# A change to a kernel

A Trainium2 kernel in raw Bass. Each change is traced through the code before it is run; then its result is given, and at the end why.

## The inputs

From the reference program:

~~~python
D_MODEL = 1024
BATCH = 1
SEQ = 256
DEPTH = 1
NSA_HEADS = 8
NSA_KV_GROUPS = 2
NSA_HPG = NSA_HEADS // NSA_KV_GROUPS
NSA_HEAD_DIM = 64
CMP_LEN = 32
CMP_STRIDE = 16
CMP_HIDDEN = 256
SEL_BLOCK = 64
SEL_TOP_N = 16
N_LOCAL_SEL = 2
WINDOW = 512
Q_BLOCK = 128
RET_HEADS = 4
RET_QK_DIM = 128
RET_V_DIM = 256
RET_CHUNK = 128
ROPE_BASE = 10000.0
REL_BUCKETS = 32
REL_MAX_DIST = 128
N_GROUPS = 4
EXPERTS_PER_GROUP = 8
N_EXPERTS = N_GROUPS * EXPERTS_PER_GROUP
EXPERT_TOP_K = 2
EXPERT_FF = 256
EPS = 1e-6
NSA_Q_W = NSA_HEADS * NSA_HEAD_DIM
NSA_KV_W = NSA_KV_GROUPS * NSA_HEAD_DIM
RET_QK_W = RET_HEADS * RET_QK_DIM
RET_V_W = RET_HEADS * RET_V_DIM
SPLITS = (NSA_Q_W, 6 * NSA_KV_W, 3 * NSA_HEADS, RET_QK_W, RET_QK_W, RET_V_W, RET_V_W, D_MODEL, D_MODEL)
IN_PROJ_W = NSA_Q_W + 6 * NSA_KV_W + 3 * NSA_HEADS + 2 * RET_QK_W + 2 * RET_V_W + 2 * D_MODEL
kernel_name = 'hybrid_nsa_retention_hmoe_block'
_drawn_inputs = setup_inputs
def setup_inputs(seed: int = 0) -> dict:
    key = jax.random.key(seed)
    ks = jax.random.split(key, 24)
    f32 = jnp.float32
    def nrm(k, shape, scale):
        return jax.random.normal(k, shape, f32) * scale
    D = D_MODEL
    return {
        'x': nrm(ks[0], (BATCH, SEQ, D), 1.0),
        'rel_bias': nrm(ks[1], (REL_BUCKETS, NSA_HEADS), 0.5),
        'norm_mix': 1.0 + nrm(ks[2], (DEPTH, D), 0.01),
        'w_in': nrm(ks[3], (DEPTH, D, IN_PROJ_W), D ** -0.5),
        'cmp_pos_k': nrm(ks[4], (DEPTH, CMP_LEN, NSA_HEAD_DIM), 0.1),
        'cmp_k_w1': nrm(ks[5], (DEPTH, CMP_LEN * NSA_HEAD_DIM, CMP_HIDDEN), (CMP_LEN * NSA_HEAD_DIM) ** -0.5),
        'cmp_k_w2': nrm(ks[6], (DEPTH, CMP_HIDDEN, NSA_HEAD_DIM), CMP_HIDDEN ** -0.5),
        'cmp_pos_v': nrm(ks[7], (DEPTH, CMP_LEN, NSA_HEAD_DIM), 0.1),
        'cmp_v_w1': nrm(ks[8], (DEPTH, CMP_LEN * NSA_HEAD_DIM, CMP_HIDDEN), (CMP_LEN * NSA_HEAD_DIM) ** -0.5),
        'cmp_v_w2': nrm(ks[9], (DEPTH, CMP_HIDDEN, NSA_HEAD_DIM), CMP_HIDDEN ** -0.5),
        'ret_norm': 1.0 + nrm(ks[10], (DEPTH, RET_V_W), 0.01),
        'w_nsa_up': nrm(ks[11], (DEPTH, NSA_Q_W, D), NSA_Q_W ** -0.5),
        'w_ret_up': nrm(ks[12], (DEPTH, RET_V_W, D), RET_V_W ** -0.5),
        'w_out': nrm(ks[13], (DEPTH, D, D), D ** -0.5),
        'norm_ffn': 1.0 + nrm(ks[14], (DEPTH, D), 0.01),
        'w_router_group': nrm(ks[15], (DEPTH, D, N_GROUPS), D ** -0.5),
        'b_router_group': nrm(ks[16], (DEPTH, N_GROUPS), 0.01),
        'w_router_expert': nrm(ks[17], (DEPTH, D, N_EXPERTS), D ** -0.5),
        'b_router_expert': nrm(ks[18], (DEPTH, N_EXPERTS), 0.01),
        'moe_w_gate': nrm(ks[19], (DEPTH, N_EXPERTS, D, EXPERT_FF), D ** -0.5),
        'moe_w_up': nrm(ks[20], (DEPTH, N_EXPERTS, D, EXPERT_FF), D ** -0.5),
        'moe_w_down': nrm(ks[21], (DEPTH, N_EXPERTS, EXPERT_FF, D), EXPERT_FF ** -0.5),
        'norm_final': 1.0 + nrm(ks[22], (D,), 0.01),
    }
def setup_inputs(seed=0):
    import zlib
    import numpy as np
    out = dict(_drawn_inputs(seed))
    spreads = {}
    factors = {'norm_mix': 3.205,
     'cmp_pos_k': 23.311,
     'ret_norm': 37.26,
     'b_router_group': 40.152,
     'b_router_expert': 32.336,
     'norm_final': 180.055,
     'cmp_pos_v': 63.527,
     'norm_ffn': 8.0}
    for name, (base, spread) in spreads.items():
        noise = np.random.default_rng([zlib.crc32(name.encode()), seed]).standard_normal(out[name].shape)
        drawn = base * np.exp(spread * noise) if base else spread * noise
        out[name] = jnp.asarray(drawn.astype(out[name].dtype))
    for name, factor in factors.items():
        out[name] = (out[name] * factor).astype(out[name].dtype)
    return out
~~~

## The kernel

This version passes the check below. Parts that the changes do not touch are left out, as marked.

~~~python
from contextlib import ExitStack
import numpy as np
import concourse.bass as bass
from concourse import mybir
F32 = mybir.dt.float32
U32 = mybir.dt.uint32
ALU = mybir.AluOpType
ACT = mybir.ActivationFunctionType
AX = mybir.AxisListType.X
P = 128
D, S = 1024, 256
KT = D // P
TT = S // P
HEADS, GROUPS, HD = 8, 2, 64
# ... lines 15 to 20 left out
NG, EPG, NE, FF = 4, 8, 32, 256
# ... lines 22 to 24 left out
NB = NE // BE
ROUNDS = S // C
NVEC = 3 * KT + CMP_LEN
# ... lines 28 to 30 left out
SLOT = KT * 512
# ... lines 32 to 41 left out
def shape_tables():
# ... lines 43 to 48 left out
    ident = np.eye(P, dtype=np.float32)
# ... lines 50 to 63 left out
    io = np.broadcast_to(np.arange(NE, dtype=np.float32), (P, NE))
    tri = (np.arange(P)[:, None] < np.arange(P)[None, :]).astype(np.float32) + np.float32(MEMBER) * np.eye(P, dtype=np.float32)
    fold = np.tile(np.eye(C, dtype=np.float32), (P // C, 1))
    packed = np.concatenate([ident, mc, hm, io, rot, dec, tri, fold, io + np.float32(MEMBER)], 1)
    return dict(buckets=buckets, packed=np.ascontiguousarray(packed))
C_ID = 0
# ... lines 70 to 72 left out
C_ROT = C_IO + NE
# ... lines 74 to 78 left out
BLOCKS = ["qr", "kv0", "kv1", "q", "kr", "w1k", "w1v", "vr0", "vr1", "gr0", "gr1",
          "ga0", "ga1", "gb0", "gb1", "upn", "upr0", "upr1", "out0"]
JOBS = (["qr0", "R", "qr1", "btab"]
        + ["kvcT", "ksT", "vs", "kwT", "vwg", "qT0", "qT1"]
        + ["S0.0", "S0.1", "S1.0", "S1.1", "kr0", "kr1", "S0.2", "S0.3", "S1.2", "S1.3", "hpk", "vrX", "hpv", "hidk"]
        + ["PT0.0", "PT0.1", "vrV", "hidv", "PT1.0", "PT1.1", "vrZ", "vrW", "PT2.0", "PT2.1", "PT3.0", "PT3.1", "cmpkv", ("ScT", 0), "Sc"]
        + ["S0.4", "S0.5", "S1.4", "S1.5", "grX", "grV", "S0.6", "S0.7", "S1.6", "S1.7", "grZ", "PcT", "PV0", "PV1", None]
        + ["PT4.0", "PT4.1", "PT5.0", "PT5.1", "grW", None, None, None, "PV2"]
        + ["PT6.0", "PT6.1", "PT7.0", "PT7.1", "gaX", "gaV", "PV3", "ST0", "ST1", "ST2", "ST3", "gaZ", "gaW", "Y00", "Y01"]
# ... lines 88 to 100 stand in the diff
SEG_BANK0 = dict(first=len(BATCH_C) % 4, body=0, last=0)
SEG_N = {s: [sum((i + SEG_BANK0[s]) % 4 == b for i in range(len(js))) for b in range(4)] for s, js in SEG.items()}
ROUND_N = [SEG_N["first"][b] + (NB - 1) * SEG_N["body"][b] + SEG_N["last"][b] for b in range(4)]
NBANK = 8
PLACE = {}
# ... lines 106 to 120 left out
BLOCK_COLS = {b: 280 * KT if b == "kv1" else 512 * KT for b in BLOCKS + ["out1"]}
DENSE = {b: (sum(list(BLOCK_COLS.values())[:i]), n) for i, (b, n) in enumerate(BLOCK_COLS.items())}
LAST_USE = dict(kv0="vs", kv1="vwg", q="qT1", qr="qr1", kr="kr1", w1k="hpk", w1v="hpv", vr0="vrW", vr1="vrW",
                gr0="grW", gr1="grW", ga0="gaW", ga1="gaW", gb0="gbW", gb1="gbW")
def build(nc, a, out):
    with ExitStack() as ctx:
        def sb(name, shape, dt=F32):
            return ctx.enter_context(nc.sbuf_tensor(name, shape, dt))
        def sem(name):
            return ctx.enter_context(nc.semaphore(name))
        bank = [ctx.enter_context(nc.psum_tensor(f"bank{i}", [P, 512], F32)) for i in range(NBANK)]
# ... lines 132 to 135 left out
        def is_full(job):
            b, n = PLACE[job]
            return full[b], n + 1
        def is_emptied(job):
            b, n = PLACE[job]
            return emptied[b], n + 1
# ... lines 142 to 149 left out
        hT = pair_a[:, 0:2048].rearrange("p (k t) -> p k t", k=KT)
# ... lines 151 to 156 left out
        def early_small(rows, *shape):
            n = int(np.prod(shape))
            v = early[0:rows, early_at[0]:early_at[0] + n]
# ... lines 160 to 166 left out
        Tb_all = sb("Tb", [P, KT + HEADS * S])
        Tb = Tb_all[:, KT:KT + HEADS * S]
        norm_cols = Tb_all[:, 0:KT]
# ... lines 170 to 200 left out
        st = sb("st", [P, 256])
        mneg = early_small(P, TT, HEADS, 2)
        mx = early_small(P, TT, HEADS, 2)
        sums = early_small(P, TT, HEADS, 2)
        coef = early_small(P, TT, HEADS, 2)
        wr = sb("wr", [P, KT, NG + NE])
        rbias = sb("rbias", [P, NG + NE])
        comb = sb("comb", [P, TT, NE])
        comb1 = sb("member", [P, TT, NE])
        ones = sb("ones", [P, P])
        posm = sb("posm", [P, TT, NE])
        selection = sb("selection", [P, 768])
        nround = sb("nround", [P, 16])
# ... lines 214 to 219 stand in the diff
        ident = cst[:, C_ID:C_ID + P]
        maskc = cst[:, C_MC:C_MC + TT * NC16].rearrange("p (t c) -> p t c", t=TT)
        headmask = cst[:, C_HM:C_HM + HEADS]
        tri = cst[:, C_TRI:C_TRI + P]
        fold = cst[:, C_FOLD:C_FOLD + C]
        iota = cst[:, C_IO:C_IO + NE]
# ... lines 226 to 230 left out
        yrT = Tb[:, :].rearrange("p (k t) -> p k t", k=KT)
# ... lines 232 to 239 left out
        m0 = nsa[:, 0:3072]
        hg = m0[:, 0:1024].rearrange("p (k s) -> p k s", k=KT)
        hid_e = wr[:, :, :].rearrange("p k n -> p (k n)")[:, 0:FF]
        selG = selection[:, 0:256].rearrange("p (t e s) -> p t e s", t=TT, e=BE)
# ... lines 244 to 249 stand in the diff
        h2T = nsa[:, 0:1024].rearrange("p (k t) -> p k t", k=KT)
        xe = Tb[:, :].rearrange("p (t d) -> p t d", t=TT)
        final = pair_a[:, 0:2048].rearrange("p (t d) -> p t d", t=TT)
        squared = pair_a[:, 2048:4096].rearrange("p (t d) -> p t d", t=TT)
        xw = Tb[:, :].rearrange("p (k t) -> p k t", k=KT)
# ... lines 255 to 257 left out
        s_cst, s_cst2, s_relone, s_vec, s_tab, s_small, s_rw, s_nf = (sem(n) for n in
# ... lines 259 to 278 left out
        s_mrg = sem("merged_ready")
        s_rm, s_ra, s_re = sem("router_maxima"), sem("router_args"), sem("router_exps")
        s_gu = [sem(f"gate_up_loaded{i}") for i in range(7)]
        s_dw_once = sem("first_down_half_loaded")
        s_dw = [[sem(f"down_half{h}_loaded{i}") for i in range(n)] for h, n in enumerate((11, 10))]
# ... lines 284 to 290 stand in the diff
        s_hch = sem("expert_vector_chain")
        s_P1, s_P6, s_P7 = sem("first_product"), sem("sixth_product"), sem("seventh_product")
        s_P1_kept, s_P6_read, s_P7_read = sem("first_product_kept"), sem("sixth_product_read"), sem("seventh_product_read")
        s_T1, s_T2, s_T3, s_T4 = (sem(f"weight_sum{i}") for i in range(1, 5))
        s_swished = sem("gate_quarter_swished")
# ... lines 296 to 301 left out
        def slot(block):
            if block == "out1":
# ... lines 304 to 306 left out
        def loaded(block):
            if block == "out1":
# ... lines 309 to 313 left out
        def cols(block, n):
            return slot(block)[:, 0:KT * n].rearrange("p (k n) -> p k n", k=KT)
# ... lines 316 to 334 left out
        def piece_ready(piece):
            return is_emptied(piece)
# ... lines 337 to 349 left out
        def loads_before(homes, home, r, once=0):
            return len(range(home + once, NE, homes)) + (r - 1) * NB
# ... lines 352 to 387 left out
        def _(sp):
            def load(bi):
                b = BLOCKS[bi]
                if bi >= NSLOT:
                    sp.wait_ge(*is_full(LAST_USE[BLOCKS[bi - NSLOT]]))
                sp.dma_start(slot(b)[:, 0:DENSE[b][1]], dense(b)).then_inc(loaded(b)[0], 16)
            for i, ks in enumerate(FIRST):
# ... lines 395 to 397 left out
                w = slice(KT + ks[0] * S if i else 0, KT + (ks[-1] + 1) * S)
                sp.dma_start(Tb_all[:, w], a["xT"][:, w]).then_inc(s_xT[i], 16)
            sp.dma_start(cst[:, 0:C_MC], a["packed"][:, 0:C_MC]).then_inc(s_cst, 16)
# ... lines 401 to 405 left out
            def expert(v, j, e):
                return v[j:NE - BE + j + 1][bass.ds(e, 1)].rearrange("e p n -> (e p) n")
# ... lines 408 to 413 left out
            def gu_half(e, k):
                w = slice(k * 2 * D, (k + 1) * 2 * D)
# ... lines 416 to 426 left out
            sp.wait_ge(*is_full("PV3"))
            first_dw(2)
            first_dw(8)
            sp.wait_ge(*is_full("Y11"))
            first_dw(3)
            sp.wait_ge(s_y, TT)
            sp.dma_start(slot("out1"), dense("out1")).then_inc(s_out1, 16)
            load(BLOCKS.index("upr1"))
            load(BLOCKS.index("out0"))
# ... lines 436 to 439 left out
            sp.wait_ge(*is_full("yrT3"))
            first_gu(0)
            vec(nffn, a["norm_ffn"][0], s_nffn)
            sp.wait_ge(*is_full("unW"))
# ... lines 444 to 450 left out
            sp.wait_ge(*is_full("urW"))
# ... lines 452 to 454 left out
            sp.wait_ge(*is_full("mT10"))
            sp.wait_ge(*is_full("mT11"))
            first_dw(10, (0,))
            sp.wait_ge(*is_full("out1"))
            first_dw(9, (0,))
            sp.wait_ge(*is_full("out2"))
# ... lines 461 to 463 left out
            sp.wait_ge(*is_full("out3"))
            gu_half(5, 0)
            sp.wait_ge(*is_full("out4"))
# ... lines 467 to 481 left out
            def reload_dw(b):
                for h in range(2):
                    sp.wait_ge(*step_full("body", f"O{h}.c", 0, b - 2))
                    last = (b - 2) * BE + NDW[h]
                    first, end = min(last, (NB - 1) * BE if b == NB - 1 else NE), min(last + BE, (NB - 1) * BE if b < NB - 1 else NE)
                    for e in range(max(first, NDW[h] + DOWN_ONCE[h]), end):
                        round_dw(h, e)
            def first_round():
# ... lines 490 to 494 left out
                for b in range(3, NB):
                    for j in range(BE - 1 if b == NB - 1 else BE):
                        reload_gu(b * BE + j)
                    if b == NB - 1:
                        e = NE - 1
                        sp.wait_ge(*piece_used(0, (e - NGU) // BE, (e - NGU) % BE))
                        home, source = GU[e % NGU].rearrange("p k j n -> p (k j n)"), expert(gate_up_v, BE - 1, NE - BE)
# ... lines 502 to 530 left out
        def _(pool):
            pool.memset(st[:, 250:251], -0.5).then_inc(s_ms, 1)
            pool.memset(ones[:, :], 1.0).then_inc(s_ones, 1)
            pool.wait_ge(s_ms, 1)
            def rstd(n, col):
                pool.wait_ge(s_rs, n)
                pool.tensor_tensor(st[:, col + 32:col + 34], st[:, col:col + 2],
                                   st[:, 250:251].broadcast_to((P, 2)), ALU.pow).then_inc(s_rstd, 1)
            pool.memset(relb[:, :], 1.0).then_inc(s_relone, 1)
            pool.memset(X[:, :, :, :], 0.0)
# ... lines 541 to 547 stand in the diff
            pool.wait_ge(*is_emptied("kvcT"))
            pool.wait_ge(s_vec, 16)
            for i in range(2):
                for g in range(GROUPS):
                    win = X[:, i, g, :].rearrange("p (c u two) -> p u c two", u=8, two=2)
                    for hi in range(2):
                        ins = pool.tensor_tensor(Xb[:, i, 8 * hi:8 * hi + 8, g, 0:NCMP], win[:, :, hi:hi + NCMP, 0],
                                                 vecT[:, 24 + 16 * i + 8 * hi:32 + 16 * i + 8 * hi].unsqueeze(2).broadcast_to((P, 8, NCMP)), ALU.add)
# ... lines 556 to 561 left out
            pool.wait_ge(*is_emptied("hidk"))
            pool.wait_ge(*is_emptied("hidv"))
            link(pool.tensor_tensor(hid2[:, :], hid[:, :], hid[:, :], ALU.mult))
            link(pool.tensor_scalar(hid2[:, :], hid2[:, :], 0.044715, 1.0, ALU.mult, ALU.add))
            pool.tensor_tensor(hid2[:, :], hid2[:, :], hid[:, :], ALU.mult).then_inc(s_garg, 1)
            pool.wait_ge(s_th, 1)
            link(pool.tensor_scalar(hid2[:, :], hid2[:, :], 1.0, 1.0, ALU.mult, ALU.add))
# ... lines 569 to 581 left out
            def router_rstd(t):
                pool.wait_ge(s_rs, 6 + t)
                pool.tensor_tensor(st[:, 36 + t:37 + t], st[:, 4 + t:5 + t], st[:, 250:251], ALU.pow).then_inc(s_rstd, 1)
            pool.wait_ge(s_nffn, 16)
            weighted("out0")
            weighted("out1")
            router_rstd(0)
            weighted("out2")
            weighted("out3")
            weighted("out4")
            router_rstd(1)
            for t in range(TT):
                pool.wait_ge(s_rs, 8 + t)
                pool.tensor_tensor(st[:, 38 + t:39 + t], st[:, 6 + t:7 + t], st[:, 250:251], ALU.pow).then_inc(s_rstd, 1)
        @block.tensor
        def _(pe):
            def begin(job):
                b, n = PLACE[job]
                if n > 0:
                    pe.wait_ge(emptied[b], n)
                return bank[b]
            def done(job, ins):
                ins.then_inc(full[PLACE[job][0]], 1)
            def have(*jobs):
                for j in jobs:
                    pe.wait_ge(*is_emptied(j))
            def mm(o, l, r, s, e):
                return nc.tensor.matmul(o, l, r, start=s, stop=e)
            def features(job, block, c0s, n=512):
                o = begin(job)
                pe.wait_ge(*loaded(block))
                for i, c0 in enumerate(c0s):
                    for k in range(KT):
                        ins = mm(o[:, i * S:(i + 1) * S], cols(block, n)[:, k, c0:c0 + P], hT[:, k, :], k == 0, k == KT - 1)
                done(job, ins)
            def tokens(job, block, ts, c0, w, n=512, h=hT):
                o = begin(job)
                pe.wait_ge(*loaded(block))
                for i, t in enumerate(ts):
                    for k in range(KT):
                        ins = mm(o[:, i * w:(i + 1) * w], h[:, k, t * P:(t + 1) * P], cols(block, n)[:, k, c0:c0 + w],
                                 k == 0, k == KT - 1)
# ... lines 624 to 629 left out
            def transposes(job, srcs):
                o = begin(job)
                for i, s in enumerate(srcs):
                    ins = nc.tensor.transpose(o[:, i * P:(i + 1) * P], s, ident)
                done(job, ins)
            def scores(t, pr):
# ... lines 636 to 638 left out
                for b in range(2):
                    for i in range(2):
                        rows = slice(i * HD, (i + 1) * HD)
                        ins = mm(os[i][:, b * S:b * S + w], qT[rows, pr, t * P:(t + 1) * P],
                                 Kd[rows, pr // 2, b * S:b * S + w], True, True)
# ... lines 644 to 651 left out
            def attend(pr):
                j = f"PV{pr}"
                have(*[f"PT{2 * pr + i}.{b}" for i in range(2) for b in range(2)])
# ... lines 655 to 667 left out
            def attend_blocks():
                have("PcT")
                for pr in range(PAIRS):
                    j, rows = f"PV{pr}", slice(pr * 2 * NC16, (pr + 1) * 2 * NC16)
                    o = begin(j) if pr >= 2 else ps(j)
                    ins = accumulate(o[:, 0:S], Vc[rows, 2 * pr:2 * pr + 2, :].rearrange("p h d -> p (h d)"), PcT[rows, :], pr >= 2, pr < 2)
# ... lines 674 to 677 left out
            for i in range(WARM):
                mm(o1[:, 0:P], ones[:, :], ones[:, :], True, True)
            def raw_queries(k):
                pe.wait_ge(s_xw, k + 1)
                for i, o in enumerate((o0, o1)):
                    for j in range(2):
                        h = 2 * i + j
                        ins = nc.tensor.matmul(o[:, j * S:(j + 1) * S], cols("qr", 512)[:, k, h * P:(h + 1) * P], xw[:, k, :],
                                               start=k == 0 and j == 0, stop=k == KT - 1, skip_group_check=True)
                    if k == KT - 1:
                        done(f"qr{i}", ins)
            for i, ks in enumerate(FIRST):
                pe.wait_ge(s_first[i], 16)
                for k in ks:
                    if k < KT - 1:
# ... lines 693 to 695 left out
            for t in range(TT):
                pe.wait_ge(s_diag, t + 1)
                ins = mm(o[:, t * P:(t + 1) * P], ones[:, :], diag[:, t * P:(t + 1) * P], True, True)
            done("R", ins)
            raw_queries(KT - 1)
# ... lines 701 to 831 left out
            for h in range(RH):
                o = begin(f"ST{h}")
                mm(o[:, 0:S], qkT[:, 1, h, 0:P], qkT[:, 0, h, :], True, True)
                done(f"ST{h}", mm(o[:, S:384], qkT[:, 1, h, P:S], qkT[:, 0, h, P:S], True, True))
# ... lines 836 to 843 left out
            def retain(t, hp):
                j = f"Y{t}{hp}"
                o = begin(j)
                for i in range(2):
                    h = 2 * hp + i
                    oo = o[:, i * RV:(i + 1) * RV]
                    ins = mm(oo, STs[:, h, t * P:(t + 1) * P], vr[:, 0, h * RV:(h + 1) * RV], True, t == 0)
                    if t == 1:
                        ins = mm(oo, STs[:, h, S:384], vr[:, 1, h * RV:(h + 1) * RV], False, True)
                done(j, ins)
            have(*[f"ST{h}" for h in range(RH)])
            have("vrX", "vrW")
# ... lines 856 to 885 left out
            have(*[f"PV{i}" for i in range(4)])
# ... lines 887 to 911 left out
            have(*[f"yrT{i}" for i in range(4)])
# ... lines 913 to 927 left out
            uW = begin("urW")
# ... lines 929 to 942 left out
            def output(o, t, kh, c0, c1):
                if c0 < 512:
                    w = cols("out0", 512)[:, 4 * kh:4 * kh + 4, c0:c1]
                    return product(o[:, 0:c1 - c0], mergedT[t][kh], w, kh == 0, kh == 1)
                w = slot("out1").rearrange("p (a k n) -> p k a n", a=2, k=KT)[:, 4 * kh:4 * kh + 4]
# ... lines 948 to 950 left out
            o0 = begin("out0")
            have("mT00")
            pe.wait_ge(*loaded("out0"))
# ... lines 954 to 956 left out
            done("urW", product(uW[:, :], r22, u21, False, True))
            merged_transposes(1, 1, 3)
            have("mT01")
            done("out0", output(o0, 0, 1, 0, 512))
            o1 = begin("out1")
            pe.wait_ge(*loaded("out1"))
# ... lines 963 to 968 left out
                transposes(j, [x[:, t, k * P:(k + 1) * P] for k in range(k0, k1)])
            def route(t, ks):
                o = begin(f"route{t}") if ks[0] == 0 else ps(f"route{t}")
                for k in ks:
# ... lines 973 to 978 stand in the diff
                    pe.wait_ge(s_member, 1)
                    mm(o[:, 0:NE], ones[:, :], comb1[:, 0, :], True, False)
                pe.wait_ge(s_M, t + 1)
                for i in range(2):
                    ins = mm(o[:, 0:NE], tri, onehot[:, t, i, :], i == 0 and t == 0, i == 1)
                done(f"pos{t}", ins)
            def counts():
                o = begin("counts")
                pe.wait_ge(s_member, 2)
                for t in range(TT):
                    ins = mm(o[:, 0:NE], ones[:, :], comb1[:, t, :], t == 0, t == 1)
                done("counts", ins)
            stream_transposes("x2T00")
            done("out1", output(o1, 0, 1, 512, D))
            o2 = begin("out2")
            have("mT10")
            output(o2, 1, 0, 0, 512)
            stream_transposes("x2T01")
            have("mT11")
# ... lines 998 to 1006 stand in the diff
            output(o4, 1, 0, 768, D)
            places(0)
            stream_transposes("x2T11")
            done("out4", output(o4, 1, 1, 768, D))
            have("x2T10")
            route(1, range(4))
            stream_transposes("x2T12")
            have("x2T11")
            route(1, range(4, 6))
            have("x2T12")
            route(1, range(6, KT))
            def add(q, l, r, s, e, w=512):
                return nc.tensor.matmul(bank[4 + q][:, 0:w], l, r, start=s, stop=e, skip_group_check=True)
            def steps(seg, r, b, weights):
# ... lines 1021 to 1069 left out
                def weight_transposes(n):
                    pe.wait_ge(s_w, n + 1)
                    o = start(f"WT.c")
                    for t in range(TT):
                        ins = nc.tensor.transpose(o[:, t * P:(t + 1) * P], selW[:, t, :, :].rearrange("p e s -> p (e s)"), ident)
                    end(f"WT.c", ins)
                def gate_up():
                    o = start("GU.c")
                    for i in range(PIECES_GU):
# ... lines 1079 to 1092 left out
                        for k in range(2):
                            if halved:
                                pe.wait_ge(*(wait if k else (s_first_step, 16)))
                            for j in range(BE):
                                ins = mm(o[j * C:(j + 1) * C, :], hg[:, 2 * i + k, j * C:(j + 1) * C], w[:, k, j, :],
# ... lines 1098 to 1103 left out
                def turn_hidden():
                    out("GU.c")
                    o = start("HT.c")
                    for f in range(2):
                        ins = nc.tensor.transpose(o[:, f * P:(f + 1) * P], hid_e[:, f * P:(f + 1) * P], ident)
                    end("HT.c", ins)
                def down(h):
# ... lines 1111 to 1113 left out
                    for f in range(2):
                        for j in range(BE):
                            ins = mm(o[j * C:(j + 1) * C, :], hide[:, f, j * C:(j + 1) * C],
                                     weights[j][1][h][:, f, :], f == 0, f == 1)
                    end(f"O{h}.c", ins)
                def combine(h):
                    out(f"O{h}.c")
                    for t in range(TT):
                        ins = add(2 * t + h, selWT[:, t * P:(t + 1) * P], o_sb[:, h, :], False, False)
# ... lines 1123 to 1126 left out
                if seg == "last":
                    pe.wait_ge(s_nf, 16)
                    for h in range(2):
                        o = start(f"NF{h}.c")
                        end(f"NF{h}.c", mm(o[:, :], ones[0:1, :], nf[0:1, h * 512:(h + 1) * 512], True, True))
# ... lines 1132 to 1146 left out
                def final_sums(q, ts=range(TT)):
                    w = slice(q % 2 * 256, q % 2 * 256 + 256)
# ... lines 1149 to 1154 left out
                def down_piece(q, f, o):
# ... lines 1156 to 1158 left out
                    for j in range(BE):
                        ins = mm(o[j * C:(j + 1) * C, 0:256], hide[:, f, j * C:(j + 1) * C], w[:, j, :], f == 0, f == 1)
# ... lines 1161 to 1206 left out
        def _(act):
            def take(job):
                act.wait_ge(*is_full(job))
                return ps(job)
            def freed(job, ins):
                ins.then_inc(emptied[PLACE[job][0]], 1)
            def copy(job, dst, src, scale=1.0):
                freed(job, nc.scalar.activation(dst, src, ACT.Copy, scale=scale))
# ... lines 1215 to 1223 left out
            copy("btab", etab[:, :], o[:, 0:384])
            act.wait_ge(*is_emptied("btab"))
# ... lines 1226 to 1229 left out
            copy("vs", vsel[:, :, :], o[:, 0:2 * P].rearrange("p (t d) -> p t d", t=TT))
            act.wait_ge(*is_emptied("R"))
# ... lines 1232 to 1236 left out
            copy("vwg", vwin[:, :, :], o[:, 0:304].rearrange("p (t d) -> p t d", t=TT))
            act.wait_ge(*is_emptied("vwg"))
            nc.scalar.activation(sg[:, :, :], vwin[:, :, P:P + 24], ACT.Tanh, scale=0.5).then_inc(s_sg, 1)
            act.wait_ge(s_ms, 2)
            for i, nm in enumerate(("cmp_k_w2", "cmp_v_w2")):
                act.dma_start(w2[:, i, :, :], a[nm][0].rearrange("(k p) d -> p k d", p=P)).then_inc(s_small, 16)
            for i in range(2):
                o = take(f"qT{i}")
                copy(f"qT{i}", qT[:, 2 * i:2 * i + 2, :], o[:, :].rearrange("p (a t) -> p a t", a=2), HD ** -0.5)
            act.dma_start(wr[:, :, NE:NE + NG], a["w_router_group"][0].rearrange("(k p) g -> p k g", p=P)).then_inc(s_rw, 16)
            act.dma_start(wr[:, :, 0:NE], a["w_router_expert"][0].rearrange("(k p) g -> p k g", p=P)).then_inc(s_rw, 16)
            act.dma_start(rbias[:, NE:NE + NG], a["b_router_group"].broadcast_to((P, NG))).then_inc(s_rw, 16)
            act.dma_start(rbias[:, 0:NE], a["b_router_expert"].broadcast_to((P, NE))).then_inc(s_rw, 16)
# ... lines 1250 to 1257 left out
            def probs_out(h):
                for b in range(2):
# ... lines 1260 to 1262 left out
                    copy(f"PT{h}.{b}", PT[:, h % 4, b, :], o[:, 0:384])
            def swish(t, n):
# ... lines 1265 to 1267 left out
                else:
                    act.wait_ge(*{(0, 1): (s_P6_read, NTH["gr"]), (1, 1): (s_P7_read, NTH["gr"]), (1, 0): is_emptied("grW")}[t, n])
                    src = y[:, t, n * 512:(n + 1) * 512]
                nc.scalar.activation(dst, src, ACT.Tanh, scale=0.5).then_inc(s_gt, 1)
            def keep_first(group):
                act.wait_ge(s_P1, NTH[group])
                nc.scalar.activation(results(group)[2], ps(f"{group}X")[:, :], ACT.Copy).then_inc(s_P1_kept, 1)
            exps(0)
            exps(1)
            def hidden_part(i):
                o = take("hp" + "kv"[i])
                copy("hp" + "kv"[i], hpart[:, i, :], o[:, 0:CMP_HID])
# ... lines 1280 to 1283 left out
            copy("hidk", hid[:, 0:64], o[:, 0:64])
# ... lines 1285 to 1287 left out
            copy("vrX", vr[:, 0, 0:512], o[:, :])
            probs_out(0)
            o = take("hidv")
            copy("hidv", hid[:, 64:128], o[:, 0:64])
# ... lines 1292 to 1298 left out
            for g in range(GROUPS):
                for r in range(2):
                    nc.scalar.activation(Kc[r * HD:(r + 1) * HD, g, r, :], o[r * HD:(r + 1) * HD, g * 16:(g + 1) * 16],
                                         ACT.Copy, scale=0.5).then_inc(s_ac, 1)
            o = take("ScT")
            copy("ScT", ScT[:, :], o[:, 0:S])
# ... lines 1305 to 1312 left out
            copy("PcT", PcT[:, :], o[:, 0:S])
# ... lines 1314 to 1318 left out
            for pr in range(2):
                o = take(f"PV{pr}")
                copy(f"PV{pr}", yaT[:, pr, :], o[:, 0:S])
            swish(1, 1)
            o = take("PV2")
            copy("PV2", yaT[:, 2, :], o[:, 0:S])
# ... lines 1325 to 1327 left out
            def gate_tanh(group, q):
                dst = {"ga": gate_a, "gb": gate_b}[group][:, q // 2, q % 2 * 512:q % 2 * 512 + 512]
                s = {"ga": s_ga, "gb": s_gb}[group]
                if q == 0:
                    ins = nc.scalar.activation(dst, take(f"{group}X")[:, :], ACT.Tanh, scale=0.5)
                    freed(f"{group}X", ins)
                    act.wait_ge(*is_emptied(f"{group}X"))
                    nc.scalar.activation(st[:, 224:225], ident[:, 0:1], ACT.Copy).then_inc(s, 1)
                    return
                act.wait_ge(*{1: (s_P6_read, NTH[group]), 3: (s_P7_read, NTH[group]), 2: is_emptied(f"{group}W")}[q])
                nc.scalar.activation(dst, results(group)[q], ACT.Tanh, scale=0.5).then_inc(s, 1)
            def merged_out(t, n):
                j = f"mT{t}{n}"
                o = take(j)
                copy(j, mergedT[t][n], o[:, :].rearrange("p (k t) -> p k t", k=4))
            act.wait_ge(*is_full("PT7.1"))
            keep_first("ga")
            o = take("PV3")
            copy("PV3", yaT[:, 3, :], o[:, 0:S])
# ... lines 1347 to 1362 left out
            def squares(i, piece):
# ... lines 1364 to 1367 left out
                nc.scalar.activation(x_squared[:, 0:c1 - c0], x[:, t, c0:c1], ACT.Square, scale=D ** -0.5,
                                     accum_out=st[:, 204 + i:205 + i]).then_inc(s_sq, 1)
            def turned(j):
                piece, k0, k1 = TURNED[j]
# ... lines 1372 to 1378 stand in the diff
                act.wait_ge(s_xr, (2, 5)[t])
                nc.scalar.activation(xe[:, t, :], xe[:, t, :], ACT.Copy, scale=st[:, 36 + t:37 + t]).then_inc(s_xn, 1)
            def seed(q):
                act.wait_ge(*is_emptied(("out2", "out1", "out0", "urW")[q]))
                for piece, (t, c0, c1) in PIECES.items():
                    if (t, c0 // 512) == divmod(q, 2):
                        act.wait_ge(*piece_ready(piece))
                nc.scalar.activation(bank[4 + q][:, :], x[:, q // 2, (q % 2) * 512:(q % 2 + 1) * 512], ACT.Copy).then_inc(s_seed, 1)
            def exps_router(t):
                act.wait_ge(s_rm, 2 * t + 1)
                nc.scalar.activation(rt[:, t, 108:109], rt[:, t, 48:49], ACT.Copy, scale=-1.0).then_inc(s_ra, 1)
                act.wait_ge(s_ra, 2 * t + 1)
# ... lines 1391 to 1393 left out
                nc.scalar.activation(rt[:, t, 115:116], rt[:, t, 96:97], ACT.Copy, scale=-1.0).then_inc(s_ra, 1)
                act.wait_ge(s_ra, 2 * t + 2)
                nc.scalar.activation(rt[:, t, 106:107], rt[:, t, 97:98], ACT.Exp, bias=rt[:, t, 115:116]).then_inc(s_re, 1)
            squares(0, "out0")
            turned("x2T00")
            squares(1, "out1")
# ... lines 1400 to 1405 stand in the diff
            turned("x2T10")
            squares(3, "out3")
            turned("x2T11")
            exps_router(0)
            squares(4, "out4")
# ... lines 1411 to 1414 left out
            def steps(seg, r, b):
                def out_of(job, dst, src=slice(0, 512)):
                    k, _ = place(seg, job, r, b)
                    act.wait_ge(*step_full(seg, job, r, b))
                    nc.scalar.activation(dst, bank[k][:, src], ACT.Copy).then_inc(emptied[k], 1)
# ... lines 1420 to 1424 left out
                if seg == "first":
                    out_of("F0.n", hg[:, 0:2, :].rearrange("p k s -> p (k s)"), slice(0, 2 * P))
# ... lines 1427 to 1436 left out
                out_of("HT.c", hide.rearrange("p f s -> p (f s)"), slice(0, 2 * P))
                out_of("WT.c", selWT[:, :], slice(0, S))
                if seg == "body":
                    out_of("O0.c", o_sb[:, 0, :])
            def one_round(r):
# ... lines 1442 to 1452 left out
                nc.scalar.activation(st[:, 223:224], ident[:, 0:1], ACT.Copy)
            rounds(act, one_round, "scalar")
            for i, (t, h) in enumerate(SUMMED):
                act.wait_ge(s_sum, i + 1)
                nc.scalar.activation(squared[:, t, h * 512:(h + 1) * 512], bank[4 + 2 * t + h][:, :], ACT.Square, scale=D ** -0.5,
                                     accum_out=st[:, 210 + 2 * t + h:211 + 2 * t + h]).then_inc(s_fsq, 1)
            for t in range(TT):
                act.wait_ge(s_xnf, t + 1)
                act.wait_ge(s_rstd, 8 + t)
                nc.scalar.activation(final[:, t, 0:512], final[:, t, 0:512], ACT.Copy, scale=st[:, 38 + t:39 + t]).then_inc(s_fq, 1)
# ... lines 1463 to 1465 left out
        def _(dve):
# ... lines 1467 to 1472 left out
            def take(job):
                dve.wait_ge(*is_full(job))
                return ps(job)
# ... lines 1476 to 1485 left out
            for t in range(TT):
                dve.wait_ge(s_x[t], 16)
                ins = V.tensor_tensor_reduce(gr[:, t, :], x[:, t, :], x[:, t, :], 1.0, 0.0, ALU.mult, ALU.add,
                                             st[:, 200 + t:201 + t])
            link(ins)
            tsc(st[:, 0:2], st[:, 200:202], 1.0 / D, EPS, ALU.mult, ALU.add).then_inc(s_rs, 1)
            weighted_x(len(FIRST) - 1)
            dve.wait_ge(s_rstd, 1)
            dve.wait_ge(s_cst, 16)
            for t in range(TT):
                tsc(diag[:, t * P:(t + 1) * P], ident, st[:, 32 + t:33 + t], None, ALU.mult, ALU.bypass).then_inc(s_diag, 1)
            o = take("R")
            dve.wait_ge(s_xw, KT)
# ... lines 1499 to 1502 left out
            def rotate(nm, s, i, turns):
# ... lines 1504 to 1509 left out
                lo, hi = slice(0, 64), slice(64, P)
                V.tensor_tensor(tmp[lo], ov[hi], turns[hi, 1:2, :].broadcast_to((64, 2, S)), ALU.mult)
                freed(j, V.tensor_tensor(tmp[hi], ov[lo], turns[lo, 1:2, :].broadcast_to((64, 2, S)), ALU.mult))
                dve.wait_ge(*is_emptied(j))
                V.tensor_tensor(q, q, tmp, ALU.add).then_inc(s_rot, 1)
# ... lines 1515 to 1517 left out
            dve.wait_ge(*is_emptied("R"))
# ... lines 1519 to 1533 left out
            def left_sums(v, s, sums):
                a11, a12, a21, a22 = left(v)
                V.tensor_tensor(s[0], a21, a22, ALU.add).then_inc(sums, 1)
# ... lines 1537 to 1557 left out
            def second_weight_sum(group):
                b11, _, _, b22 = quarters(group)
                dve.wait_ge(*is_full(f"{group}V"))
                dve.wait_ge(s_T3, NTH[group])
                V.tensor_tensor(b22, b22, b11, ALU.subtract).then_inc(s_T2, 1)
            def fourth_weight_sum(group):
                _, _, b21, b22 = quarters(group)
                dve.wait_ge(*is_full(f"{group}X"))
                dve.wait_ge(s_T2, NTH[group])
                V.tensor_tensor(b21, b21, b22, ALU.subtract).then_inc(s_T4, 1)
            def fifth_product(group):
# ... lines 1569 to 1573 left out
                dve.wait_ge(*is_emptied(f"{group}Z"))
                freed(f"{group}V", V.tensor_tensor(c12, o[:, :], c22, ALU.add))
            def sixth_product(group):
                c12 = results(group)[1]
                dve.wait_ge(s_P6, NTH[group])
                dve.wait_ge(*is_emptied(f"{group}V"))
                V.tensor_tensor(c12, ps(f"{group}W")[:, :], c12, ALU.add).then_inc(s_P6_read, 1)
            def seventh_product(group):
                c22 = results(group)[3]
                dve.wait_ge(s_P7, NTH[group])
                V.tensor_tensor(c22, ps(f"{group}W")[:, :], c22, ALU.add).then_inc(s_P7_read, 1)
# ... lines 1585 to 1594 left out
            def biased(h):
                dve.wait_ge(s_U[h], 16)
                if h >= 4:
                    dve.wait_ge(*is_full(f"PT{h - 4}.1"))
# ... lines 1599 to 1607 left out
                for t in range(TT):
                    dve.wait_ge(*is_emptied(f"S{t}.{h}"))
# ... lines 1610 to 1658 left out
            dve.wait_ge(*is_emptied("Sc"))
# ... lines 1660 to 1674 left out
            def swish(t, n):
# ... lines 1676 to 1681 left out
                else:
                    V.scalar_tensor_tensor(g, g, 1.0, y[:, t, n * 512:(n + 1) * 512], ALU.add, ALU.mult).then_inc(s_swished, 1)
# ... lines 1684 to 1700 left out
            V.tensor_tensor(wr[:, :, :], wr[:, :, :], vecT[:, KT:2 * KT].unsqueeze(2).broadcast_to((P, KT, NG + NE)), ALU.mult).then_inc(s_wr, 1)
# ... lines 1702 to 1705 left out
            def retained(t, hp):
# ... lines 1707 to 1714 left out
                tsc(st[:, 8 + 4 * i:10 + 4 * i], st[:, 120:124].rearrange("p (a b) -> p b a", b=2)[:, 1, :], EPS, None,
                    ALU.add, ALU.bypass).then_inc(s_rs, 1)
# ... lines 1717 to 1721 left out
            def gated(t):
                for q in range(2):
                    dve.wait_ge(*is_emptied(f"Y{t}{q}"))
                if t == 0:
                    dve.wait_ge(*is_emptied("grX"))
# ... lines 1727 to 1740 left out
            for i in range(4):
                dve.wait_ge(*is_emptied(f"PV{i}"))
# ... lines 1743 to 1768 left out
            for i in range(4):
                dve.wait_ge(*is_emptied(f"yrT{i}"))
# ... lines 1771 to 1778 left out
            def merge(t, n):
                w = slice(n * 512, n * 512 + 512)
                V.tensor_tensor(gate_a[:, t, w], gate_a[:, t, w], gate_b[:, t, w], ALU.add).then_inc(s_mrg, 1)
# ... lines 1782 to 1794 left out
            dve.wait_ge(*is_emptied("unX"))
            freed("urX", gate_up("ur", 0, take("urX")[:, :]))
            dve.wait_ge(*is_emptied("urX"))
# ... lines 1798 to 1806 left out
            dve.wait_ge(*is_emptied("unW"))
# ... lines 1808 to 1813 left out
            dve.wait_ge(*is_emptied("urW"))
# ... lines 1815 to 1832 left out
            def places(t):
# ... lines 1834 to 1837 left out
                dve.wait_ge(*is_emptied(f"pos{t}"))
# ... lines 1839 to 1843 left out
            def router(t):
# ... lines 1845 to 1849 left out
                dve.wait_ge(*is_emptied(f"route{t}"))
# ... lines 1851 to 1858 left out
                V.tensor_tensor(onehot[:, t, :, :], iota.unsqueeze(1).broadcast_to((P, 2, NE)),
                                ri[:, t, 8:10].unsqueeze(2).broadcast_to((P, 2, NE)), ALU.is_equal).then_inc(s_M, 1)
                dve.wait_ge(s_M, t + 1)
                V.tensor_tensor(comb1[:, t, :], onehot[:, t, 0, :], onehot[:, t, 1, :], ALU.add).then_inc(s_member, 1)
# ... lines 1863 to 1876 left out
            def count_rounds():
                o = take("counts")
                freed("counts", V.tensor_reduce(nround[:, 0:1], o[:, 0:NE], AX, ALU.max))
                dve.wait_ge(*is_emptied("counts"))
# ... lines 1881 to 1897 left out
            def steps(seg, r, b):
# ... lines 1899 to 1905 left out
                def hidden():
                    dve.wait_ge(s_tanh, n + 1)
                    k, _ = place(seg, "GU.c", r, b if seg == "body" else 0)
                    V.scalar_tensor_tensor(hid_e, th_sb, 1.0, bank[k][:, 0:FF], ALU.add, ALU.mult).then_inc(s_hch, 1)
# ... lines 1910 to 1919 left out
                if seg == "first":
                    if not isinstance(r, int):
                        V.tensor_scalar(posm[:, :, :], posm[:, :, :], -float(C), None, ALU.add, ALU.bypass).then_inc(s_shift, 1)
# ... lines 1923 to 1964 left out
            def mean_square(t):
                V.scalar_tensor_tensor(st[:, 6 + t:7 + t], st[:, 210 + 2 * t:211 + 2 * t], EPS, st[:, 211 + 2 * t:212 + 2 * t],
                                       ALU.add, ALU.add).then_inc(s_rs, 1)
# ... lines 1968 to 1987 left out
def columns(x, norm_mix, norm_ffn, ret_norm, pos_k, pos_v):
    xT = x[0].reshape(S, KT, P).transpose(2, 1, 0).reshape(P, KT * S)
    xT = np.concatenate([np.asarray(norm_mix)[0].reshape(KT, P).T, xT], 1)
    rows = [np.asarray(v)[0].reshape(-1, P) for v in (norm_mix, norm_ffn, ret_norm, pos_k, pos_v)]
# ... lines 1992 to 2028 left out
~~~

## The check

Each version is built for the chip and then run in the instruction-level simulator with its race detector on. The run must end, and the outputs must be finite and agree with the reference within bounds. A version can fail by a data race, a semaphore race, a deadlock, NaN or inf, wrong values, a read of memory that it has not written, or a refusal by the build. The simulator fills memory that was never written with NaN and refuses most reads of bytes that still belong to an earlier tile.

## Change 1, to the kernel above

~~~diff
--- before.py
+++ after.py
@@ -88,13 +88,14 @@
         + ["gbX", "gbV", "Y10", "Y11", "gbZ", "gbW", "unX", "unV", "yrT0", "yrT1", "yrT2", "yrT3", "unZ", "unW"])
 BANK0 = 5
 END_JOBS = [("urX", 3), ("urV", 4), ("urZ", 5), ("urW", 7), ("mT00", 2), ("mT01", 1), ("out0", 6), ("mT11", 0), ("out1", 5),
-            ("mT10", 2), ("x2T00", 1), ("out2", 4), ("x2T01", 3), ("route0", 0), ("out3", 1), ("x2T10", 2), ("out4", 3),
+            ("mT10", 2), ("x2T00", 1), ("out2", 4), ("x2T01", 3), ("route0T", 2), ("route0", 0), ("out3", 1), ("x2T10", 2), ("out4", 3),
             ("pos0", 1), ("x2T11", 0), ("route1", 0), ("x2T12", 2), ("pos1", 2), ("counts", 2)]
 PIECES = dict(out0=(0, 0, 512), out1=(0, 512, 1024), out2=(1, 0, 512), out3=(1, 512, 768), out4=(1, 768, 1024))
 TURNED = dict(x2T00=("out0", 0, 4), x2T01=("out1", 4, 8), x2T10=("out2", 0, 4), x2T11=("out3", 4, 6), x2T12=("out4", 6, 8))
 NTH = dict(vr=1, gr=2, ga=3, gb=4, un=5, ur=6)
 BATCH_C = ["GU.c", "HT.c", "WT.c"]
 PIECES_GU = KT // 2
+ROUTE_ROWS = (slice(0, NG + NE), slice(64, 64 + NG + NE))
 FINAL_C = ["NF0.c", "NF1.c"]
 SUMMED = ((0, 0), (1, 0), (0, 1), (1, 1))
 SEG = dict(first=["G0.n", "F0.n", "G1.n"], body=BATCH_C + ["G0.n", "O0.c", "G1.n", "O1.c"], last=FINAL_C + BATCH_C + [f"O{q}.c" for q in range(4)])
@@ -214,6 +215,7 @@
         nround_i = sb("nround_i", [P, 1], mybir.dt.int32)
         rt = sb("rt", [P, TT, 128])
         ri = sb("ri", [P, TT, 16], U32)
+        route_fold = st[:, 130:130 + NG + NE]
         nffn = cst[:, C_ROT:C_ROT + D]
         rtmp = yaT[:, 0:2, :].rearrange("p a t -> p (a t)")
         bdram = nc.dram_tensor("bias_rows", (HEADS, P, 384), F32, kind="Internal").ap()
@@ -244,6 +246,7 @@
         onehot = selection[:, 256:384].rearrange("p (t a e) -> p t a e", t=TT, a=2)
         selW = selection[:, 256:512].rearrange("p (t e s) -> p t e s", t=TT, e=BE)
         selWT = selection[:, 512:768]
+        routeT = selection[:, 512:512 + P]
         o_sb = nsa[:, 3072:4096].rearrange("p (h n) -> p h n", h=2)
         m1 = cst[:, C_ROT + D:C_ROT + D + 512]
         hide, th_sb = m1[:, 0:256].rearrange("p (f s) -> p f s", f=2), m1[:, 256:512]
@@ -284,7 +287,7 @@
         s_used, s_first_step = sem("gate_up_pieces_used"), sem("last_piece_first_step_loaded")
         s_out1 = sem("out1_loaded")
         s_sq, s_xn, s_xr, s_w = sem("squares_summed"), sem("x_normed"), sem("expert_input_done"), sem("selection_weights_ready")
-        s_wr = sem("router_weights_scaled")
+        s_wr, s_fold = sem("router_weights_scaled"), sem("router_fold_ready")
         s_nffn, s_nr = sem("ffn_norm_loaded"), sem("rounds_ready")
         s_sel, s_tanh = sem("selection_ready"), sem("expert_tanh")
         s_shift = sem("slots_shifted")
@@ -541,7 +544,10 @@
             pool.memset(Xb[:, :, :, :, :], 0.0)
             pool.memset(Kc[:, :, :, :], 0.0)
             pool.memset(rt[:, :, :], -3e38)
+            pool.memset(routeT, 0.0)
             pool.memset(Pc[:, :, :, :], NEG).then_inc(s_ms, 1)
+            pool.wait_ge(s_cst, 16)
+            pool.tensor_tensor(route_fold, ident[:, ROUTE_ROWS[0]], ident[:, ROUTE_ROWS[1]], ALU.add).then_inc(s_fold, 1)
             pool.wait_ge(s_tab, 32)
             pool.tensor_copy(relb_rep, relb.unsqueeze(2).broadcast_to((BUCKETS + 1, HEADS, P // HEADS))).then_inc(s_rep, 1)
             rstd(1, 0)
@@ -973,6 +979,16 @@
                     ins = mm(o[:, 0:NG + NE], h2T[:, k, :], wr[:, k, :], k == 0, k == KT - 1)
                 if ks[-1] == KT - 1:
                     done(f"route{t}", ins)
+            def route_turned():
+                o = begin("route0T")
+                for k in range(KT):
+                    ins = mm(o[ROUTE_ROWS[k % 2], 0:P], wr[:, k, :], h2T[:, k, :], k < 2, k >= KT - 2)
+                done("route0T", ins)
+            def route_back():
+                have("route0T")
+                pe.wait_ge(s_fold, 1)
+                o = begin("route0")
+                done("route0", mm(o[:, 0:NG + NE], routeT, route_fold, True, True))
             def places(t):
                 o = begin(f"pos{t}")
                 if t == 1:
@@ -998,9 +1014,10 @@
             done("out2", output(o2, 1, 1, 0, 512))
             pe.wait_ge(s_wr, 1)
             have("x2T00", "x2T01")
-            route(0, range(KT))
+            route_turned()
             o3 = begin("out3")
             output(o3, 1, 0, 512, 768)
+            route_back()
             stream_transposes("x2T10")
             done("out3", output(o3, 1, 1, 512, 768))
             o4 = begin("out4")
@@ -1372,7 +1389,7 @@
                 t = PIECES[piece][0]
                 o = take(j)
                 if t == 1:
-                    act.wait_ge(*is_full("route0"))
+                    act.wait_ge(*is_full("route0T"))
                 copy(j, h2T[:, k0:k1, :], o[:, 0:(k1 - k0) * P].rearrange("p (k t) -> p k t", k=k1 - k0))
             def normed(t):
                 act.wait_ge(s_rstd, 6 + t)
@@ -1400,6 +1417,9 @@
             turned("x2T01")
             seed(1)
             normed(0)
+            o = take("route0T")
+            nc.scalar.activation(routeT[ROUTE_ROWS[0], :], o[ROUTE_ROWS[0], 0:P], ACT.Copy)
+            copy("route0T", routeT[ROUTE_ROWS[1], :], o[ROUTE_ROWS[1], 0:P])
             squares(2, "out2")
             seed(0)
             seed(2)
~~~

### Trace

1. Hunks in order.
- END_JOBS: new job `route0T` in bank 2, between `mT10` and `x2T10`.
- `ROUTE_ROWS` = partitions 0:36 and 64:100.
- `route_fold` = `st[:, 130:166]`.
- `routeT` = `selection[:, 512:640]`, the first half of `selWT`.
- New semaphore `s_fold`.
- Pool: `memset(routeT, 0.0)`; after `s_cst` ≥ 16, `route_fold` = `ident[:, 0:36]` + `ident[:, 64:100]`, incrementing `s_fold`.
- PE: `route_turned` (8 matmuls into bank 2) and `route_back` (one matmul into bank 0, job `route0`).
- PE order: `route_turned` replaces `route(0, ...)`; `route_back` follows the first half of `out3`.
- ACT `turned`: for t == 1 waits on `route0T` in place of `route0`.
- ACT: two copies from bank 2 into `routeT`, the second freeing `route0T`.

2. Arithmetic. `mm(o[ROUTE_ROWS[k % 2], 0:P], wr[:, k, :], h2T[:, k, :], k < 2, k >= KT - 2)`: lhsT is [128, 36], rhs [128, 128], output [36, 128]. k = 0 starts rows 0:36, k = 1 starts rows 64:100, k = 4 adds to 0:36, k = 6 and 7 stop. Rows 0:36 hold the even-k sum, rows 64:100 the odd-k sum, expert by token. `route_fold[p, j]` is 1 at p = j and p = 64 + j. `routeT.T @ route_fold` gives out[token, j] = even + odd, shape [128, 36], the old logits in the old layout.

3. Does the start at k = 1 clear the bits of the k = 0 group? The Trainium skill, "PSUM — Partial Sum Buffer", states that a first matmul clears the bank only on the quadrants it writes, ⌈M/32⌉·32 partitions from its first, and that groups in different quadrants of one bank are independent. M = 36 covers 0–63 for the even group and 64–127 for the odd. The two are disjoint, so both accumulate correctly. Both matmuls use all 128 rows, so they differ as column tiles only, which may share a bank.

4. Legality. Output starts 0 and 64 are legal tile columns. ACT reads PSUM and writes SBUF at starts 0 and 64, 36 partitions each, input and output aligned. Pool touches only SBUF fp32. `mm` passes no `skip_group_check`; the two open groups sit on disjoint partitions and quadrants. The passing `down` holds several partition-sliced groups open in one bank through `mm` as well, which supports step 3 without replacing it. One 64-column output tile at 64 is the operand form least attested in the printed lines.

5. Who writes `routeT` before `route_back` reads all 128 partitions? Rows 36:64 and 100:128 come only from the Pool memset; they meet zero rows of `route_fold`, and 0 × 0 is finite. Order to the PE read: the memset carries no increment, but `s_fold` is incremented by a later Pool instruction, and so is `s_ms`. The Trainium skill, "GPSIMD Engine Reference", states that each core serves its own 16 partitions and takes the next instruction after finishing its share, and that completion needs all eight cores. `pe.wait_ge(s_fold, 1)` therefore stands behind the memset. ACT overwrites rows 0:36 and 64:100 after `act.wait_ge(s_ms, 2)`, the increment on the `Pc` memset that directly follows the new one; the write-after-write is closed by that line.

6. The first ACT copy has no increment; `have("route0T")` waits for the second. The PSUM page states the ScalarE queue is strict FIFO, which is issue order. The two copies have the same size on the same pipeline, write disjoint partitions, and neither reads the other's output. The reader is another engine waiting on the later instruction's completion increment. The Trainium skill does not say outright that ScalarE completes in order; its same-engine warning concerns read-after-write with no semaphore, which is not this pattern. A small doubt stays open.

7. Is `st[:, 130:166]` free? Printed uses: 0:2, 4:8, 8+4i:10+4i, 32:40, 120:124, 200:214, 223:225, 250, and `rstd` at col+32. None overlaps. Other uses of `st` may lie in lines left out. `s_cst` has one printed DMA, covering `cst[:, 0:C_MC]`, which holds `ident`; the wait for 16 is the full count.

8. `routeT` against `selWT`. The write `out_of("WT.c", selWT...)` follows `WT.c` full, a PE job issued after `route_back`, and matmuls complete in program order. The PE read ends before ACT overwrites. Before routing no printed line but the Pool memset writes `selection[:, 512:640]`.

9. Bank 2. Sequence: `mT00`, `mT10`, `route0T`, `x2T10`, `x2T12`, `pos1`, `counts`. With `mT10` at index n, `begin("route0T")` waits emptied ≥ n+1, already met by `have("mT10")`. `begin("x2T10")` waits emptied ≥ n+2, given by the second ACT copy. Each job still has one `done` and one `freed`. Absolute counts come from `PLACE`, whose construction is left out. Both ACT reads precede the PE's next write to the bank.

10. Bank 0. `route0` follows `mT11`, met by `have("mT11")`. It is now filled later, still before `x2T11`, whose `begin` waits for DVE to empty `route0`. The job keeps its single `done`.

11. The moved wait. Of the two, only `route_turned` reads `h2T`; `route_back` reads `routeT` and `route_fold`. `done("route0T", ins)` sits on the last of the eight matmuls, so `turned("x2T10")` overwriting `h2T[:, 0:4]` is ordered by `is_full("route0T")`. `pe.wait_ge(s_wr, 1)` and `have("x2T00", "x2T01")` still precede the reads of `wr` and `h2T`. The later alias `hid_e` over `wr` comes after `route1`, unchanged.

12. Deadlock? PE now blocks at `have("route0T")` until ACT passes `turned("x2T01")`, `seed(1)` and `normed(0)`. `seed(1)` needs `out1` emptied: PE finished `out1` earlier. `normed(0)` needs `s_rstd` ≥ 6 and `s_xr` ≥ 2. Pool runs `weighted("out0")`, `weighted("out1")`, `router_rstd(0)` before touching `out2`; `router_rstd(0)` waits `s_rs` ≥ 6 from DVE, which needs the squares of `out0` and `out1`, both earlier on ACT. A cycle would need DVE to wait on `route0` or `out3` before giving `s_rs` 6 or emptying `out1`. That DVE order is left out. In the passing version PE already needed `out1`'s data for `x2T01` ahead of `route0`. `begin("out3")` on bank 1 waits for `x2T00`, emptied. Pool's new `s_cst` wait depends only on an SP DMA issued with no printed wait on Pool, and `s_ms` reaches 2 before it.

13. Space and precision. No new SBUF or PSUM tensor; one more semaphore. The extra fp32 matmul multiplies by 0 and 1 and reorders the sum, a rounding-level change.

14. Weighing. No fault follows from the printed lines. The riskiest new access is the PE read of `routeT` in `route_back`, written by Pool and two ACT copies; it is closed by `have("route0T")` and `pe.wait_ge(s_fold, 1)`. Remaining doubts, all only possible: an unseen use of `st[:, 130:166]`, the unsignalled first copy, the builder's view of the 36-column outputs, and the unseen DVE order. The version is expected to pass.

Verdict before the run: it passes the check (chance of passing: 73 in 100).

### Result

The version passed the check. It also gave the right result on a Trainium2 chip.

## Why change 1 passed

A near version failed with a data race:

~~~text
PsumBankConflict: PSUM bank conflict (core 0): PE WRITE(bank0) and the earlier PE WRITE(bank0) both use PSUM bank 0, partitions 0-31, and nothing orders them: the earlier instruction is PE instruction #590 and engine PE is only synchronized with PE instructions through #585. PSUM collision: two Tensor Engine matmuls from different row tiles (stationary operands at SBUF partitions 0 and 64, tiling mode 64x128) write the same PSUM bank quadrant (partitions 0-127 and 0-127) without ordering. The PE array runs different row tiles of one tiling mode concurrently; on trn2 this is NRT error 1004 (PSUM_COLLISION) at 4 or more fp32 columns per matmul and silently wrong sums at 1-2 columns.
[cut]
~~~

From that version to this one (the hunks that bear on the fault; 4 others are left out):

~~~diff
--- before.py
+++ after.py
@@ -544,5 +545,8 @@
             pool.memset(Kc[:, :, :, :], 0.0)
             pool.memset(rt[:, :, :], -3e38)
+            pool.memset(routeT, 0.0)
             pool.memset(Pc[:, :, :, :], NEG).then_inc(s_ms, 1)
+            pool.wait_ge(s_cst, 16)
+            pool.tensor_tensor(route_fold, ident[:, ROUTE_ROWS[0]], ident[:, ROUTE_ROWS[1]], ALU.add).then_inc(s_fold, 1)
             pool.wait_ge(s_tab, 32)
             pool.tensor_copy(relb_rep, relb.unsqueeze(2).broadcast_to((BUCKETS + 1, HEADS, P // HEADS))).then_inc(s_rep, 1)
@@ -983,8 +987,7 @@
             def route_back():
                 have("route0T")
+                pe.wait_ge(s_fold, 1)
                 o = begin("route0")
-                for i, rows in enumerate(ROUTE_ROWS):
-                    ins = mm(o[:, 0:NG + NE], routeT[rows, :], ident[rows, rows], i == 0, i == 1)
-                done("route0", ins)
+                done("route0", mm(o[:, 0:NG + NE], routeT, route_fold, True, True))
             def places(t):
                 o = begin(f"pos{t}")
~~~

The place most exposed is `route_back`, which must add the even-k and odd-k sums into `o[:, 0:NG + NE]` of bank 0. It does so with one matmul over all 128 rows: `mm(o[:, 0:NG + NE], routeT, route_fold, True, True)`.

The near version used a loop: `mm(o[:, 0:NG + NE], routeT[rows, :], ident[rows, rows], i == 0, i == 1)`. Its stationary operands start at SBUF partitions 0 and 64, and both write partitions 0-127 of bank 0. That matches the message: row tiles at 0 and 64, tiling mode 64x128, bank 0, no PE wait between them. These are likely #590 and its successor.

The rule stands in the message and in the Trainium skill, "PSUM — Partial Sum Buffer": different row tiles of one tiling mode may not write one bank quadrant unsynchronised, while different column tiles may share a bank. `route_turned` uses column tiles only, at output partitions 0 and 64, on disjoint quadrants.

The single matmul reads rows 36:64 and 100:128 of `routeT` too. `pool.memset(routeT, 0.0)` writes them, and `pe.wait_ge(s_fold, 1)` orders the Pool work before the read. The near version had no memset, but it read only the rows that ACT writes; no run of the single matmul without the memset is shown.

The trace in hindsight. Steps 2, 3 and 5 decided it: the fold arithmetic, column tiles on quadrants 0–63 and 64–127, and the memset behind `s_fold`. The trace applied the row-tile test to `route_turned` only; it never said that the one full-row matmul in `route_back` is what avoids a row-tile collision in bank 0. Steps 7, 9 and 12 rested on left-out lines (other `st` uses, `PLACE`, the DVE order). The pass settles those, and the build's acceptance of the 36-column outputs from step 4. For step 6, the detector accepted the unsignalled first copy; the right result on the chip is consistent with it but proves no ScalarE completion order.

To carry over. When matmuls sum partition slices into one PSUM output, check where each stationary operand starts in SBUF: different row tiles of one tiling mode writing one bank quadrant must be ordered on PE, for example by a wait or an explicit drain, or avoided, as here with one full-row matmul, and that matmul needs every row it reads written first.
